# A change to a kernel

A Trainium2 kernel in Tile. Each change is traced through the code before it is run; then its result is given, and at the end why.

## The inputs

From the reference program:

~~~python
D_MODEL = 1024
BATCH = 1
SEQ = 2048
DEPTH = 1
CHUNK = 64
GMLP_BLOCK = 128
SB_QBLOCK = 128
MIX_WIDTH = D_MODEL
WIDTH_A = MIX_WIDTH // 2
WIDTH_B = MIX_WIDTH - WIDTH_A
HEAD_DIM = 64
HEADS_A = WIDTH_A // HEAD_DIM
HEADS_B = WIDTH_B // HEAD_DIM
IN_WIDTH = 3 * WIDTH_A + 4 * WIDTH_B
DEEPNORM_ALPHA = (2 * DEPTH) ** 0.25
DEEPNORM_BETA = (8 * DEPTH) ** -0.25
LN_EPS = 1e-5
kernel_name = "hybrid_gmlp_stickbreaking_deepnorm_adaln"
_first_inputs = setup_inputs
_narrow_inputs = setup_inputs
_drawn_inputs = setup_inputs
def setup_inputs(seed: int = 0) -> dict:
    key = jax.random.key(seed)
    ks = jax.random.split(key, 12)
    f32 = jnp.float32
    x = jax.random.normal(ks[0], (BATCH, SEQ, D_MODEL), f32)
    c = jax.random.normal(ks[1], (BATCH, D_MODEL), f32)
    w_ada = jax.random.normal(ks[2], (DEPTH, D_MODEL, 3 * D_MODEL), f32) * (0.1 * D_MODEL ** -0.5)
    b_ada = jax.random.normal(ks[3], (DEPTH, 3 * D_MODEL), f32) * 0.02
    w_in = jax.random.normal(ks[4], (DEPTH, D_MODEL, IN_WIDTH), f32) * D_MODEL ** -0.5
    ln_v_g = 1.0 + 0.02 * jax.random.normal(ks[5], (DEPTH, WIDTH_A), f32)
    ln_v_b = 0.02 * jax.random.normal(ks[6], (DEPTH, WIDTH_A), f32)
    w_spatial = jax.random.normal(ks[7], (DEPTH, HEADS_A, GMLP_BLOCK, GMLP_BLOCK), f32) * GMLP_BLOCK ** -0.5
    b_spatial = 1.0 + 0.02 * jax.random.normal(ks[8], (DEPTH, HEADS_A, GMLP_BLOCK), f32)
    w_out = jax.random.normal(ks[9], (DEPTH, MIX_WIDTH, D_MODEL), f32) * (MIX_WIDTH ** -0.5 * DEEPNORM_BETA)
    ln_g = 1.0 + 0.02 * jax.random.normal(ks[10], (DEPTH, D_MODEL), f32)
    ln_b = 0.02 * jax.random.normal(ks[11], (DEPTH, D_MODEL), f32)
    return {"x": x, "c": c, "w_ada": w_ada, "b_ada": b_ada, "w_in": w_in,
            "ln_v_g": ln_v_g, "ln_v_b": ln_v_b, "w_spatial": w_spatial, "b_spatial": b_spatial,
            "w_out": w_out, "ln_g": ln_g, "ln_b": ln_b}
def setup_inputs(seed=0):
    import zlib
    import numpy as np
    out = dict(_first_inputs(seed))
    spreads = {}
    factors = {'b_ada': 4.771,
     'ln_v_g': 8.0,
     'ln_v_b': 8.0,
     'b_spatial': 8.0,
     'ln_g': 2.923,
     'ln_b': 2.83}
    for name, (base, spread) in spreads.items():
        noise = np.random.default_rng([zlib.crc32(name.encode()), seed]).standard_normal(out[name].shape)
        drawn = base * np.exp(spread * noise) if base else spread * noise
        out[name] = __import__('jax').numpy.asarray(drawn.astype(out[name].dtype))
    for name, factor in factors.items():
        out[name] = (out[name] * factor).astype(out[name].dtype)
    return out
def setup_inputs(seed=0):
    out = dict(_narrow_inputs(seed))
    wider = {'ln_v_g': 6.09, 'ln_v_b': 5.61, 'b_spatial': 5.46, 'ln_g': 3.28, 'ln_b': 3.29}
    for name, times in wider.items():
        mean = out[name].mean()
        out[name] = (mean + times * (out[name] - mean)).astype(out[name].dtype)
    return out
def setup_inputs(seed=0):
    import zlib
    import numpy as np
    out = dict(_drawn_inputs(seed))
    spreads = {}
    factors = {}
    for name, (base, spread) in spreads.items():
        noise = np.random.default_rng([zlib.crc32(name.encode()), seed]).standard_normal(out[name].shape)
        drawn = base * np.exp(spread * noise) if base else spread * noise
        out[name] = __import__('jax').numpy.asarray(drawn.astype(out[name].dtype))
    for name, factor in factors.items():
        out[name] = (out[name] * factor).astype(out[name].dtype)
    return out
~~~

## The kernel

This version passes the check below.

~~~python
import math
from contextlib import ExitStack
import concourse.bass as bass
import concourse.tile as tile
from concourse import mybir
from concourse.masks import make_identity
from concourse._compat import with_exitstack
F32 = mybir.dt.float32
F32R = mybir.dt.float32r
AF = mybir.ActivationFunctionType
ALU = mybir.AluOpType
PSUM = bass.MemoryType.PSUM
DRAM = bass.MemoryType.DRAM
P = 128
D = 1024
S = 2048
NB = D // P
CH = 512
NC = S // CH
H = 8
HD = 64
WA = 512
EPS = 1e-5
ALPHA = 2.0 ** 0.25
GC2 = 1.0 / 0.044715
GSC = 2.0 * math.sqrt(2.0 / math.pi) * 0.044715
ZSC = 1.0 / math.sqrt(HD)
G_U, G_VA, G_ZA, G_Q, G_K, G_VB, G_ZB = range(7)
@with_exitstack
def layer_kernel(ctx: ExitStack, tc: tile.TileContext, x, c, w_ada, b_ada, w_in, ln_v_g, ln_v_b,
                 w_spatial, b_spatial, w_out, ln_g, ln_b, out):
    nc = tc.nc
    x = x[0]
    c = c[0]
    w_ada = w_ada[0]
    b_ada = b_ada[0]
    w_in = w_in[0]
    w_out = w_out[0]
    out = out[0]
    const = ctx.enter_context(tc.tile_pool(name="const", bufs=1))
    dram = ctx.enter_context(tc.tile_pool(name="dram", bufs=1, space=DRAM))
    k_d = [dram.tile([2, H, HD, CH], F32, name=f"k_d{i}") for i in range(NC)]
    q_d = [dram.tile([2, H, HD, CH], F32, name=f"q_d{i}") for i in range(NC)]
    v_d = [dram.tile([H, 4, P, P], F32, name=f"v_d{i}") for i in range(NC)]
    zb_d = [dram.tile([4, P, CH], F32, name=f"zb_d{i}") for i in range(NC)]
    ht_d = [dram.tile([NB, P, 2, CH], F32, name=f"ht_d{i}") for i in range(NC)]
    gm_d = [dram.tile([P, 4, WA], F32, name=f"gm_d{i}") for i in range(NC)]
    ma_d = [dram.tile([P, 2, 4, CH], F32, name=f"ma_d{i}") for i in range(NC)]
    mb_d = [dram.tile([P, 2, 4, CH], F32, name=f"mb_d{i}") for i in range(NC)]
    wo_d = dram.tile([2, 4, P, 2, 2, 512], F32, name="wo_d")
    gate_d = dram.tile([1, D], F32, name="gate_d")
    store = nc.gpsimd
    def split(hi, lo, src, eng=None, sub=None):
        if eng == "act":
            nc.scalar.copy(hi, src)
        else:
            nc.vector.tensor_copy(hi, src)
        (sub or nc.vector).tensor_tensor(lo, src, hi.bitcast(F32), op=ALU.subtract)
    mhalf = const.tile([P, 1], F32, name="mhalf")
    nc.vector.memset(mhalf, -0.5)
    def rstd(dst, var):
        nc.gpsimd.tensor_scalar(dst, var, EPS, None, op0=ALU.add)
        nc.gpsimd.tensor_tensor(dst, dst, mhalf, op=ALU.pow)
    const.tile([P, 24], F32, name="pad_left")
    ident = const.tile([P, P], F32, name="ident")
    make_identity(nc, ident)
    ones = const.tile([P, P], F32, name="ones")
    nc.vector.memset(ones, 1.0)
    zero = const.tile([P, 1], F32, name="zero")
    nc.vector.memset(zero, 0.0)
    least = const.tile([P, CH], F32, name="least")
    nc.gpsimd.memset(least, 0.0)
    nc.gpsimd.affine_select(least[:, CH - P:CH], least[:, CH - P:CH], pattern=[[-1, P]], compare_op=ALU.is_gt, fill=1.0,
                            base=0, channel_multiplier=1)
    cb = const.tile([3 * NB, P], F32, name="cb")
    nc.scalar.dma_start(cb[0:NB], c.rearrange("(b p) -> b p", p=P))
    nc.scalar.dma_start(cb[NB:3 * NB], b_ada[0:2 * D].rearrange("(b p) -> b p", p=P))
    mod_t = const.tile([P, 2 * NB], F32, name="mod_t")
    vend = const.tile([HD, H, 4 * NC], F32, name="vend")
    warm = const.tile([P, 1], F32, name="warm")
    nc.scalar.activation(warm, zero, AF.Sigmoid)
    right = ctx.enter_context(tc.tile_pool(name="right", bufs=1, side="right"))
    ps = ctx.enter_context(tc.tile_pool(name="ps", bufs=1, space=PSUM))
    def pad_right():
        right.tile([P, 56], F32, tag="pad", bufs=1, name="pad_right")
    def w4(nm, shape=(P, 2, 512), dt=F32R):
        return right.tile(list(shape), dt, tag="w", bufs=16, name=nm)
    def raw4(nm, shape=(P, 2, 512)):
        return right.tile(list(shape), F32, tag="raw", bufs=3, name=nm)
    def ht4(nm, shape=(P, 2, CH), dt=F32R):
        return right.tile(list(shape), dt, tag="ht", bufs=8, name=nm)
    def r2(nm, dt=F32, shape=(P, 512)):
        return right.tile(list(shape), dt, tag="t2", bufs=10, name=nm)
    def pj(nm, shape=(P, 512)):
        return ps.tile(list(shape), F32, tag="pj", bufs=2, name=nm)
    def tr(nm, shape=(P, 512)):
        return ps.tile(list(shape), F32, tag="tr", bufs=3, name=nm)
    def zt(nm):
        return ps.tile([P, 2, CH], F32, tag="z", bufs=1, name=nm)
    def load_w(g, b2, nm):
        raw = raw4(f"raw_{nm}_{b2}")
        nc.sync.dma_start(raw, w_in[b2 * 256:(b2 + 1) * 256, g * 512:(g + 1) * 512]
                          .rearrange("(b p) n -> p b n", p=P))
        return raw
    def room(ws, b2, nm):
        ws.append((w4(f"wh_{nm}_{b2}"), w4(f"wl_{nm}_{b2}")))
        return ws[-1]
    def quarter(ws, g, b2, nm):
        return (load_w(g, b2, nm),) + room(ws, b2, nm)
    def split_steps(ws, g, nm, ahead=1):
        raws = [load_w(g, b2, nm) for b2 in range(ahead)]
        yield
        for b2 in range(4):
            if ahead == 1 and b2 < 3:
                raws.append(load_w(g, b2 + 1, nm))
            split(*room(ws, b2, nm), raws[b2], "act")
            if ahead > 1 and b2 + ahead < 4:
                raws.append(load_w(g, b2 + ahead, nm))
            yield
    def load_ht(ci, nm):
        hts = []
        for b in range(NB):
            ht = ht4(f"ht_{nm}_{ci}_{b}")
            nc.sync.dma_start(ht.bitcast(F32), ht_d[ci][b])
            hts.append(ht)
        return hts
    def mm3(acc, hts, ws, b, m, chan):
        sl = slice(m * P, (m + 1) * P)
        wh, wl = ws[b // 2][0][:, b % 2, :], ws[b // 2][1][:, b % 2, :]
        hh, hl = hts[b][:, 0, :], hts[b][:, 1, :]
        if chan:
            trip = ((wh[:, sl], hh), (wl[:, sl], hh), (wh[:, sl], hl))
        else:
            trip = ((hh[:, sl], wh), (hh[:, sl], wl), (hl[:, sl], wh))
        for i, (l_, r_) in enumerate(trip):
            nc.tensor.matmul(acc, l_, r_, start=(b == 0 and i == 0), stop=(b == NB - 1 and i == 2))
    def project(hts, tiles, nm, first=False, last=False):
        groups = [tiles[0:2]] if first else [[t] for t in tiles[0:2]]
        groups += [[t] for t in tiles[2:-2]]
        groups += [tiles[-2:]] if last else [[t] for t in tiles[-2:]]
        for group in groups:
            accs = [pj(f"{nm}_{t[1]}_{t[2]}_{i}") for i, t in enumerate(group)]
            for b in range(NB + 2 * (len(group) - 1)):
                for i, (acc, (ws, m, chan, put)) in enumerate(zip(accs, group)):
                    if 0 <= b - 2 * i < NB:
                        mm3(acc, hts, ws, b - 2 * i, m, chan)
                        yield 648
                    if b - 2 * i == NB - 1:
                        put(acc)
    def silu(dst, src):
        nc.scalar.activation(dst, src, AF.Sigmoid)
        nc.vector.tensor_tensor(dst, src, dst, op=ALU.mult)
    def gelu(t, dst, src):
        nc.scalar.copy(dst, src)
        nc.scalar.activation(t, dst, AF.Square)
        nc.vector.scalar_tensor_tensor(t, t, GC2, dst, op0=ALU.add, op1=ALU.mult)
        nc.scalar.activation(t, t, AF.Sigmoid, scale=GSC)
        nc.vector.tensor_tensor(dst, dst, t, op=ALU.mult)
    def store_heads(t2, eng, dst, src, nm):
        hi, lo = t2(f"eh_{nm}", F32R), t2(f"el_{nm}", F32R)
        split(hi, lo, src, "act")
        for i, e in enumerate((hi, lo)):
            eng.dma_start(dst[i], e.bitcast(F32))
    def run(gen):
        for _ in gen:
            pass
    def prep_out():
        def load(b):
            raw = raw4(f"woraw_{b}", (P, D))
            nc.sync.dma_start(raw, w_out[b * P:(b + 1) * P, :])
            return raw
        gate = raw4("gate_all", (P, D))
        nc.sync.dma_start(gate, gate_d.broadcast_to([P, D]))
        raws = [load(0), load(1)]
        yield
        for b in range(NB):
            raw = raws[b]
            nc.vector.tensor_tensor(raw, raw, gate, op=ALU.mult)
            for i in range(2):
                cs = slice(i * 512, (i + 1) * 512)
                hi, lo = r2(f"woh_{b}_{i}", F32R), r2(f"wol_{b}_{i}", F32R)
                split(hi, lo, raw[:, cs], "act")
                store.dma_start(wo_d[i, b // 2][:, b % 2, 0, :], hi.bitcast(F32))
                store.dma_start(wo_d[i, b // 2][:, b % 2, 1, :], lo.bitcast(F32))
            if b + 2 < NB:
                raws.append(load(b + 2))
            yield
    kept = [None]
    def qz_chunk(ci, hts, w_q, w_z):
        def put_q(m, acc):
            store_heads(r2, store, q_d[ci].rearrange("two (m h) d s -> two m (h d) s", h=2)[:, m], acc, f"q{ci}_{m}")
        def put_z(m, acc):
            sg = r2(f"sz_{ci}_{m}")
            silu(sg, acc)
            store.dma_start(zb_d[ci][m], sg)
        tiles = [(w_q, m, True, lambda acc, m=m: put_q(m, acc)) for m in range(4)]
        tiles += [(w_z, m, True, lambda acc, m=m: put_z(m, acc)) for m in range(4)]
        yield from project(hts, tiles, f"pqz_{ci}", ci > 0, 0 < ci < NC - 1)
    with ExitStack() as sa:
        pa = sa.enter_context(tc.tile_pool(name="pa", bufs=1))
        def p2(nm, dt=F32):
            return pa.tile([P, CH], dt, tag="t2a", bufs=8, name=nm)
        vrow = pa.tile([4 * NC, 576], F32, name="vrow")
        nc.vector.memset(vrow[:, 512:576], 0.0)
        cb_ps = tr("cb_ps", (P, 3 * NB))
        nc.tensor.transpose(cb_ps, cb, ident[0:3 * NB, 0:3 * NB])
        cb_t = const.tile([P, 3 * NB], F32, name="cb_t")
        nc.vector.tensor_copy(cb_t, cb_ps)
        c_t, bada_t = cb_t[:, 0:NB], cb_t[:, NB:3 * NB]
        def hta(nm, shape=(P, 2, CH), dt=F32R):
            return pa.tile(list(shape), dt, tag="hta", bufs=8, name=nm)
        def load_x(ci, b2):
            xt = pa.tile([P, 4, 256], F32, tag="xt", bufs=4, name=f"xt_{ci}_{b2}")
            nc.sync.dma_start(xt, x[ci * CH:(ci + 1) * CH, b2 * 256:(b2 + 1) * 256]
                              .rearrange("(t p) n -> p t n", p=P))
            return xt
        def turn_x(ci, b, xt):
            tp = tr(f"xT_{ci}_{b}")
            for t in range(4):
                nc.tensor.transpose(tp[:, t * P:(t + 1) * P], xt[:, t, (b % 2) * P:(b % 2 + 1) * P], ident)
            return tp
        def hidden(ci, b, tp):
            hf = p2(f"hf_{ci}_{b}")
            nc.scalar.activation(hf, tp, AF.Identity, bias=mod_t[:, b:b + 1], scale=mod_t[:, NB + b:NB + b + 1])
            return hf, ht4(f"hta_{ci}_{b}") if ci % 2 else hta(f"hta_{ci}_{b}")
        def modulate(ci, b, tp):
            hf, ht = hidden(ci, b, tp)
            split(ht[:, 0, :], ht[:, 1, :], hf)
            if ci < NC - 1:
                nc.gpsimd.dma_start(ht_d[ci][b], ht.bitcast(F32))
            return ht
        def load_ada(b0, nb):
            rows = 4 // nb
            wts = []
            for r in range(NB // rows):
                wt = hta(f"wada_{b0}_{r}", (P, rows, 2, nb * P), F32)
                for i in range(2):
                    nc.sync.dma_start(wt[:, :, i, :], w_ada[r * rows * P:(r + 1) * rows * P,
                                                            i * D + b0 * P:i * D + (b0 + nb) * P]
                                      .rearrange("(b p) n -> p b n", p=P))
                wts += [wt[:, i] for i in range(rows)]
            return wts
        def modulation(b0, nb, wts):
            macc = p2(f"macc_{b0}")[:, 0:2 * nb * P].rearrange("p (two n) -> p two n", two=2)
            yield macc
            for b, wt in enumerate(wts):
                if b == 0:
                    nc.vector.tensor_scalar(macc, wt, c_t[:, b:b + 1], None, op0=ALU.mult)
                else:
                    nc.vector.scalar_tensor_tensor(macc, wt, c_t[:, b:b + 1], macc, op0=ALU.mult, op1=ALU.add)
                yield
        def modulation_sum(b0, nb, macc):
            mod_ps = ps.tile([P, 2 * nb], F32, tag="tr", bufs=3, name=f"mod_ps_{b0}")
            for i in range(2):
                for j in range(nb):
                    nc.tensor.matmul(mod_ps[:, i * nb + j:i * nb + j + 1], macc[:, i, j * P:(j + 1) * P],
                                     ones[:, 0:1], start=True, stop=True)
            return mod_ps
        def modulation_put(b0, nb, mod_ps):
            for i in range(2):
                cs = slice(i * NB + b0, i * NB + b0 + nb)
                nc.vector.scalar_tensor_tensor(mod_t[:, cs], mod_ps[:, i * nb:(i + 1) * nb], float(i), bada_t[:, cs],
                                               op0=ALU.add, op1=ALU.add)
        def make_gate():
            gacc = raw4("gacc", (P, D))
            def load(b):
                wt = raw4(f"wgate_{b}", (P, D))
                nc.sync.dma_start(wt, w_ada[b * P:(b + 1) * P, 2 * D:3 * D])
                return wt
            nxt = load(0)
            yield 0
            for b in range(NB):
                wt, nxt = nxt, load(b + 1) if b < NB - 1 else None
                yield 0
                if b == 0:
                    nc.vector.tensor_scalar(gacc, wt, c_t[:, 0:1], None, op0=ALU.mult)
                else:
                    nc.vector.scalar_tensor_tensor(gacc, wt, c_t[:, b:b + 1], gacc, op0=ALU.mult, op1=ALU.add)
            gate = raw4("gate", (P, D))
            bg = raw4("bgate", (P, D))
            nc.sync.dma_start(bg, b_ada[2 * D:3 * D].unsqueeze(0).broadcast_to([P, D]))
            yield 0
            for i in range(2):
                cs = slice(i * 512, (i + 1) * 512)
                gp = pj(f"gp_{i}")
                nc.tensor.matmul(gp, ones, gacc[:, cs], start=True, stop=True)
                nc.vector.scalar_tensor_tensor(gate[:, cs], gp, 1.0, bg[:, cs], op0=ALU.add, op1=ALU.add)
                yield 0
            nc.gpsimd.dma_start(gate_d, gate[0:1, :])
        def put_k(ci, m, acc):
            store_heads(p2, nc.gpsimd, k_d[ci].rearrange("two (m h) d s -> two m (h d) s", h=2)[:, m], acc, f"k{ci}_{m}")
        vraw, vstep = {}, []
        def put_v(ci, m, acc):
            b = 4 * ci + m
            vraw[b] = r2(f"vr_{b}")
            nc.scalar.copy(vraw[b], acc)
            nc.gpsimd.dma_start(vrow[b:b + 1, 0:512], vraw[b][P - 1:P, :])
            if b < 4 * NC - 1:
                shift_v(b + 1)
            if b == 0:
                shift_v(0)
        def shift_v(b):
            vs = r2(f"vsh_{b}")
            nc.gpsimd.dma_start(vs[1:P, :], vraw[b][0:P - 1, :])
            if b:
                nc.gpsimd.dma_start(vs[0:1, :], vraw[b - 1][P - 1:P, :])
            else:
                nc.gpsimd.memset(vs[0:1, :], 0.0)
            vstep.append((b, vs))
        def step_v(left):
            while len(vstep) > left:
                b, vs = vstep.pop(0)
                vt = pa.tile([P, H, 2, HD], F32R, tag="vt", bufs=2, name=f"vt_{b}")
                nc.vector.tensor_tensor(vs, vs, vraw.pop(b), op=ALU.subtract)
                split(vt[:, :, 0, :], vt[:, :, 1, :], vs.rearrange("p (h d) -> p h d", d=HD), "act")
                nc.gpsimd.dma_start(v_d[b // 4][:, b % 4].rearrange("h p e -> p h e"),
                                    vt.bitcast(F32).rearrange("p h two d -> p h (two d)"))
        def put_vend():
            tp = tr("vendT", (P, H, 4 * NC))
            for h in range(H):
                nc.tensor.transpose(tp[:, h, :], vrow[:, h * HD:h * HD + P], ident[0:4 * NC, 0:4 * NC])
            nc.scalar.copy(vend, tp[0:HD])
        w_k, w_v = [], []
        ET = mybir.EngineType
        with tc.manual_schedule(engines={ET.PE, ET.SP, ET.DVE, ET.Activation}):
            zacc = zt("acc0")
            accs = [(pj("pk_0_0"), w_k, 0, True), (pj("pk_0_1"), w_k, 1, True), (tr("pk_0_2"), w_k, 2, True),
                    (ps.tile([P, 512], F32, tag="pv", bufs=1, name="pk_0_3"), w_k, 3, True),
                    (zacc[:, 0, :], w_v, 3, False), (zacc[:, 1, :], w_v, 2, False)]
            hts = []
            pending = []
            def main(n):
                for b, (acc, ws, m, chan) in pending[0:n]:
                    mm3(acc, hts, ws, b, m, chan)
                del pending[0:n]
            def advance(k=None):
                while k is None or k > 0:
                    if next(msteps, 0) == 0:
                        return
                    k = None if k is None else k - 1
            def high(raw, hi, lo):
                nc.scalar.copy(hi, raw)
            def low(raw, hi, lo, eng):
                eng.tensor_tensor(lo, raw, hi.bitcast(F32), op=ALU.subtract)
            parts = ((0, 1), (1, 1), (2, 2), (4, 2), (6, 2))
            xts = []
            wts = load_ada(*parts[0])
            xts.append(load_x(NC - 1, 0))
            rk = quarter(w_k, G_K, 0, "k")
            rv = None
            msteps = modulation(*parts[0], wts)
            macc = next(msteps)
            advance()
            for n, (b0, nb) in enumerate(parts):
                tps = [turn_x(NC - 1, b0, xts[b0 // 2])]
                mod_ps = modulation_sum(b0, nb, macc)
                main(1)
                fresh = b0 % 2 == 0
                rk0 = rk
                if n < len(parts) - 1:
                    b1, nb1 = parts[n + 1]
                    wts = load_ada(b1, nb1)
                    if n == 0:
                        rv = quarter(w_v, G_VB, 0, "v")
                    msteps = modulation(b1, nb1, wts)
                    macc = next(msteps)
                rv0 = rv
                if fresh:
                    high(*rk0)
                modulation_put(b0, nb, mod_ps)
                if nb == 2:
                    tps.append(turn_x(NC - 1, b0 + 1, xts[b0 // 2]))
                if fresh:
                    low(*rk0, nc.vector)
                hs = []
                for i in range(nb):
                    hs.append(hidden(NC - 1, b0 + i, tps[i]))
                    nc.scalar.copy(hs[i][1][:, 0, :], hs[i][0])
                if fresh:
                    high(*rv0)
                    low(*rv0, nc.gpsimd)
                advance(3)
                for i in range(nb):
                    hf, ht = hs[i]
                    nc.vector.tensor_tensor(ht[:, 1, :], hf, ht[:, 0, :].bitcast(F32), op=ALU.subtract)
                    hts.append(ht)
                    if i < nb - 1:
                        advance(1)
                if n < len(parts) - 1 and b1 % 2 == 0:
                    xts.append(load_x(NC - 1, b1 // 2))
                    rk = quarter(w_k, G_K, b1 // 2, "k")
                    rv = quarter(w_v, G_VB, b1 // 2, "v")
                advance()
                main(len(pending))
                pending += [(b, a) for b in range(b0, b0 + nb) for a in accs]
                main(len(pending) - 6)
            main(len(pending))
        with tc.manual_schedule(engines={ET.PE, ET.SP, ET.DVE, ET.Activation}):
            xnext = [load_x(NC - 2, b2) for b2 in range(NB // 2)]
            for m in range(4):
                put_k(NC - 1, m, accs[m][0])
            for m in range(2):
                put_v(NC - 1, 3 - m, accs[4 + m][0])
            nxt, ht0 = [], hts
            gate_steps = make_gate()
            for ci in range(NC - 1, -1, -1):
                first = ci == NC - 1
                steps = [] if first else [(w_k, m, True) for m in range(4)]
                steps += [(w_v, m, False) for m in range(1 if first else 3, -1, -1)]
                atoms = len(steps) * NB
                due = [atoms - 1 - (NB - 1 - b) * (2 if first else 3) for b in range(NB)]
                xt = xnext if first else [load_x(ci - 1, b2) for b2 in range(NB // 2)] if ci else []
                if ci == NC - 2:
                    for b in range(NB):
                        nc.sync.dma_start(ht_d[NC - 1][b], ht0[b].bitcast(F32))
                for n, (ws, m, tr_) in enumerate(steps):
                    acc = pj(f"pkv_{ci}_{n}")
                    for b in range(NB):
                        mm3(acc, hts, ws, b, m, tr_)
                        while ci and len(nxt) < NB and due[len(nxt)] <= n * NB + b:
                            bb = len(nxt)
                            nxt.append(modulate(ci - 1, bb, turn_x(ci - 1, bb, xt[bb // 2])))
                    (put_k if tr_ else put_v)(ci, m, acc)
                    step_v(3 if not tr_ else 3 - n)
                    if ci < 2:
                        next(gate_steps, None)
                    if ci == 0 and n == 2:
                        w_q = []
                        w_steps = split_steps(w_q, G_Q, "q")
                    if ci == 0 and n >= 2:
                        next(w_steps, None)
                if ci:
                    hts, nxt = nxt, []
            run(gate_steps)
            run(w_steps)
            w_z = []
            w_steps = split_steps(w_z, G_ZB, "z", 2)
            for i, _ in enumerate(qz_chunk(0, hts, w_q, w_z)):
                if i in (3, 9, 17):
                    step_v(2 - (3, 9, 17).index(i))
                if i == 24:
                    put_vend()
                if i in (0, 8, 12, 20, 25):
                    next(w_steps, None)
                if i == 16:
                    hq = load_ht(1, "qz")
    pad_right()
    at = ctx.enter_context(tc.tile_pool(name="at", bufs=1))
    waiting = []
    def later(ns, gen):
        waiting.append([ns, gen])
    def gmlp_v():
        w_va = []
        run(split_steps(w_va, G_VA, "va"))
        ws = [w4(f"ws_{i}", (P, H, P)) for i in range(2)]
        ws_raw = raw4("ws_raw", (P, H, P))
        nc.sync.dma_start(ws_raw, w_spatial[0].rearrange("h i j -> i h j"))
        ws_f = raw4("ws_f", (P, H, P))
        for g in range(2):
            tp = tr(f"wsT_{g}")
            for i in range(4):
                nc.tensor.transpose(tp[:, i * P:(i + 1) * P], ws_raw[:, 4 * g + i, :], ident)
            nc.scalar.copy(ws_f[:, 4 * g:4 * g + 4, :], tp.rearrange("p (a b) -> p a b", b=P))
            yield 900
        nc.vector.memset(ws_f[64:128, :, 0:64], 0.0)
        split(ws[0], ws[1], ws_f)
        bs_t = const.tile([P, H], F32, name="bs_t")
        bs_raw = const.tile([H, P], F32, name="bs_raw")
        nc.sync.dma_start(bs_raw, b_spatial[0])
        tp = tr("bsT", (P, H))
        nc.tensor.transpose(tp, bs_raw, ident[0:H, 0:H])
        nc.vector.tensor_copy(bs_t, tp)
        yield 60
        lvgb = raw4("lvgb", (P, 2, WA))
        nc.sync.dma_start(lvgb[:, 0, :], ln_v_g.broadcast_to([P, WA]))
        nc.sync.dma_start(lvgb[:, 1, :], ln_v_b.broadcast_to([P, WA]))
        for ci in range(NC - 1, -1, -1):
            if ci < NC - 1:
                kept[0] = load_ht(ci, "va")
            hts = kept[0]
            vs = [(w4(f"vh_{ci}_{i}", (P, 4, WA // 2)), w4(f"vl_{ci}_{i}", (P, 4, WA // 2))) for i in range(2)]
            def put_v(t, acc):
                gv = r2(f"gv_{ci}_{t}")
                gelu(r2(f"gt_{ci}_{t}"), gv, acc)
                st = const.tile([P, 6], F32, tag="st6", bufs=2, name=f"st_{ci}_{t}")
                nc.vector.bn_stats(st, gv)
                mv = const.tile([P, 2], F32, tag="mv", bufs=2, name=f"mv_{ci}_{t}")
                nc.vector.bn_aggr(mv, st)
                rs = const.tile([P, 1], F32, tag="rs", bufs=2, name=f"rs_{ci}_{t}")
                rstd(rs, mv[:, 1:2])
                nc.vector.scalar_tensor_tensor(gv, gv, mv[:, 0:1], lvgb[:, 0, :], op0=ALU.subtract, op1=ALU.mult)
                nc.vector.scalar_tensor_tensor(gv, gv, rs, lvgb[:, 1, :], op0=ALU.mult, op1=ALU.add)
                for i, (vh, vl) in enumerate(vs):
                    split(vh[:, t, :], vl[:, t, :], gv[:, i * 256:(i + 1) * 256], "act", nc.gpsimd)
            za_steps = split_steps(w_za, G_ZA, "za")
            for i, ns in enumerate(project(hts, [(w_va, t, False, lambda acc, t=t: put_v(t, acc)) for t in range(4)],
                                           f"pva_{ci}", ci < NC - 1, ci > 0)):
                yield ns
                if ci == 0 and i in (17, 23, 25, 27, 29):
                    next(za_steps)
            for hp in range(H // 2):
                later(8300 + 2000 * hp, mix(ci, hp, vs[hp // 2], ws, bs_t))
    def mix(ci, hp, vs, ws, bs_t):
        mp = tr(f"mp_{ci}_{hp}", (P, 2, 4, HD))
        mx = r2(f"mx_{ci}_{hp}", F32, (P, 4, P))
        for i in range(2):
            h = 2 * hp + i
            cs = slice(h % 4 * HD, (h % 4 + 1) * HD)
            nc.tensor.matmul(mp[:, i], ws[0][:, h, :], vs[0][:, :, cs], start=True, stop=False)
            nc.tensor.matmul(mp[:, i], ws[1][:, h, :], vs[0][:, :, cs], start=False, stop=False)
            nc.tensor.matmul(mp[:, i], ws[0][:, h, :], vs[1][:, :, cs], start=False, stop=True)
        for i in range(2):
            h = 2 * hp + i
            nc.scalar.activation(mx[:, :, i * HD:(i + 1) * HD], mp[:, i], AF.Identity, bias=bs_t[:, h:h + 1])
        store.dma_start(gm_d[ci][:, :, hp * P:(hp + 1) * P], mx)
        yield 660
    def gmlp_uz():
        w_u = []
        u_steps, wo_steps = split_steps(w_u, G_U, "u"), prep_out()
        for ci in range(NC):
            hts = load_ht(ci, "uz") if ci else kept[0]
            mxs, sgs, loaded = {}, {}, {}
            def load_mx(t):
                loaded[t] = r2(f"mxl_{ci}_{t}")
                nc.sync.dma_start(loaded[t], gm_d[ci][:, t, :])
            if ci:
                load_mx(0)
            def put_u(t, acc):
                if t not in loaded:
                    load_mx(t)
                mx = loaded[t]
                if t < 3:
                    load_mx(t + 1)
                gu = r2(f"gu_{ci}_{t}")
                gelu(r2(f"gtu_{ci}_{t}"), gu, acc)
                if t in sgs:
                    nc.vector.tensor_tensor(gu, gu, sgs[t], op=ALU.mult)
                nc.vector.tensor_tensor(mx, mx, gu, op=ALU.mult)
                if t in sgs:
                    later(8000, turn_a(ci, t, mx))
                else:
                    mxs[t] = mx
            def put_za(t, acc):
                sg = r2(f"sga_{ci}_{t}")
                silu(sg, acc)
                if t not in mxs:
                    sgs[t] = sg
                    return
                nc.vector.tensor_tensor(mxs[t], mxs[t], sg, op=ALU.mult)
                later(8000, turn_a(ci, t, mxs[t]))
            u = [(w_u, t, False, lambda acc, t=t: put_u(t, acc)) for t in range(4)]
            za = [(w_za, t, False, lambda acc, t=t: put_za(t, acc)) for t in range(4)]
            tiles = za + u if ci == 0 else u + za if ci == NC - 1 else u[0:2] + za[0:2] + u[2:4] + za[2:4]
            for i, ns in enumerate(project(hts, tiles, f"puz_{ci}", ci > 0, ci < NC - 1)):
                yield ns
                if ci == 0 and i in (6, 8, 18, 25, 28):
                    next(u_steps)
                if ci == 0 and i == 36 or ci and i % 16 == 9:
                    next(wo_steps, None)
    def turn_a(ci, t, mx):
        tp = tr(f"oT_{ci}_{t}", (P, 4, P))
        for m in range(4):
            nc.tensor.transpose(tp[:, m, :], mx[:, m * P:(m + 1) * P], ident)
        oh, ol = r2(f"oh_{ci}_{t}", F32R, (P, 4, P)), r2(f"ol_{ci}_{t}", F32R, (P, 4, P))
        split(oh, ol, tp, "act")
        for i, o_ in enumerate((oh, ol)):
            store.dma_start(ma_d[ci][:, i, :, t * P:(t + 1) * P], o_.bitcast(F32))
        yield 448
    wo, w_za, lgb = [], [], []
    def out_chunk(ci):
        def load_wo(js):
            for j in js:
                w = w4(f"wo_{j}")
                nc.sync.dma_start(w.bitcast(F32), wo_d[j // 8, j % 8 // 2][:, j % 2])
                wo.append(w)
        mts, xrs, sts, early = {}, {}, {}, {}
        def load(t):
            for i in range(2):
                mt = ht4(f"mt_{ci}_{t}_{i}", (P, NB, P))
                nb = 3 if ci == NC - 1 else 4
                for j, src, k in ((0, ma_d, 4), (1, mb_d, nb)):
                    nc.sync.dma_start(mt[:, 4 * j:4 * j + k, :].bitcast(F32), src[ci][:, i, 0:k, t * P:(t + 1) * P])
                mts[t, i] = mt
            xrs[t] = raw4(f"xr_{ci}_{t}", (P, D))
            store.dma_start(xrs[t], x[ci * CH + t * P:ci * CH + (t + 1) * P, :])
            sts[t] = const.tile([P, 2, 6], F32, tag="st12", bufs=4, name=f"ost_{ci}_{t}")
            if not lgb and t == 2:
                for i, v in enumerate((ln_g, ln_b)):
                    w = ht4(f"lgb_{i}", (P, D), F32)
                    nc.sync.dma_start(w, v.broadcast_to([P, D]))
                    lgb.append(w)
        def part(t, c2, acc, blocks):
            for b in blocks:
                w = wo[8 * c2 + b]
                ms = [last[t // 2][i][:, t * P:(t + 1) * P] if ci == NC - 1 and b == NB - 1 else mts[t, i][:, b, :]
                      for i in range(2)]
                for i, (l_, r_) in enumerate(((0, 0), (0, 1), (1, 0))):
                    nc.tensor.matmul(acc, ms[l_], w[:, r_, :], start=(b == 0 and i == 0),
                                     stop=(b == NB - 1 and i == 2))
                yield 648
        def half(t, c2):
            acc, b0 = early.get((ci, t, c2)), NB - 1
            if acc is None:
                acc, b0 = pj(f"po_{ci}_{t}_{c2}"), 0
            cs = slice(c2 * 512, (c2 + 1) * 512)
            yield from part(t, c2, acc, range(b0, NB))
            nc.vector.scalar_tensor_tensor(xrs[t][:, cs], xrs[t][:, cs], ALPHA, acc, op0=ALU.mult, op1=ALU.add)
            nc.vector.bn_stats(sts[t][:, c2, :], xrs[t][:, cs])
        def norm(t):
            xr = xrs[t]
            mv = const.tile([P, 2], F32, tag="mv", bufs=2, name=f"omv_{ci}_{t}")
            nc.vector.bn_aggr(mv, sts[t])
            rs = const.tile([P, 1], F32, tag="rs", bufs=2, name=f"ors_{ci}_{t}")
            rstd(rs, mv[:, 1:2])
            rows = slice(ci * CH + t * P, ci * CH + (t + 1) * P)
            if ci < NC - 1 or t < 2:
                nb = const.tile([P, 1], F32, tag="nb", bufs=2, name=f"onb_{ci}_{t}")
                nc.vector.scalar_tensor_tensor(nb, mv[:, 0:1], -1.0, rs, op0=ALU.mult, op1=ALU.mult)
                nc.scalar.activation(xr, xr, AF.Identity, bias=nb, scale=rs)
                nc.vector.tensor_tensor(xr, xr, lgb[0], op=ALU.mult)
                nc.vector.tensor_tensor(xr, xr, lgb[1], op=ALU.add)
                (nc.sync if ci == NC - 1 else store).dma_start(out[rows, :], xr)
                return
            for cs in (slice(0, 512), slice(512, D)):
                nc.vector.scalar_tensor_tensor(xr[:, cs], xr[:, cs], mv[:, 0:1], lgb[0][:, cs],
                                               op0=ALU.subtract, op1=ALU.mult)
                nc.vector.scalar_tensor_tensor(xr[:, cs], xr[:, cs], rs, lgb[1][:, cs], op0=ALU.mult, op1=ALU.add)
                nc.sync.dma_start(out[rows, cs], xr[:, cs])
        order = [(t, c2) for t in range(4) for c2 in range(2)]
        if ci == 0:
            load_wo(range(NB))
            for t in range(3):
                load(t)
            load_wo(range(NB, 2 * NB))
            order = [(t, c2) for c2 in range(2) for t in range(3)] + order[6:]
        if ci == NC - 1:
            assert len(stored) == 3
        for t, c2 in order:
            if ci == NC - 1 and c2 == 0 and t % 2 == 0:
                assert len(stored) == 3
                load(t)
                for i in range(2):
                    early[ci, t, i] = acc = pj(f"po_{ci}_{t}_{i}")
                    yield from part(t, i, acc, range(NB - 1))
                while len(last) <= t // 2 or slot[0] <= last[t // 2][2]:
                    yield None
            if not c2 and t not in xrs:
                load(t)
            yield from half(t, c2)
            if c2:
                norm(t)
    def a2(nm, dt=F32):
        return at.tile([P, CH], dt, tag="t2", bufs=6, name=nm)
    class Head:
        def __init__(self, ci, h):
            self.k, self.v = {}, {}
            for s_ in range(ci, -1, -1):
                self.k[s_] = at.tile([P, CH], F32R, tag="ks", bufs=6, name=f"ks_{ci}_{h}_{s_}")
                for i in range(2):
                    nc.sync.dma_start(self.k[s_][i * HD:(i + 1) * HD].bitcast(F32), k_d[s_][i, h])
                if s_ == ci:
                    self.q = at.tile([P, 2, CH], F32R, tag="qt", bufs=2, name=f"qt_{ci}_{h}")
                    for i in range(2):
                        nc.sync.dma_start(self.q[i * HD:(i + 1) * HD].bitcast(F32), q_d[ci][:, h].rearrange("two d s -> d two s"))
                self.v[s_] = at.tile([P, 4, P], F32R, tag="vs", bufs=6, name=f"vs_{ci}_{h}_{s_}")
                nc.sync.dma_start(self.v[s_].bitcast(F32), v_d[s_][h].rearrange("b p e -> p b e"))
    heads, outs, zbs, last, stored = {}, {}, {}, [], []
    slot = [0]
    class Unit:
        def __init__(self, ci, h, g, s_, prev):
            self.ci, self.h, self.g, self.s, self.prev = ci, h, g, s_, prev
            self.nm = f"{ci}_{h}_{g}_{s_}"
            self.diag = s_ == ci
            self.wid = [P * (2 * g + 1), P * (2 * g + 2)] if self.diag else [CH, CH]
            self.size = sum(self.wid)
            self.rng = [(slice(j, j + 1), self.wid[j]) for j in range(2)] if self.diag else [(slice(0, 2), CH)]
            self.nkb = self.wid[1] // P
            self.j0 = [0 if (kb + 1) * P <= self.wid[0] else 1 for kb in range(self.nkb)]
        def load(self):
            if self.g == 0 and self.diag:
                heads[self.ci, self.h] = Head(self.ci, self.h)
            if self.g == 1 and self.diag and self.h % 2 == 1:
                m = self.h // 2
                zbs[self.ci, m] = a2(f"zb_{self.ci}_{m}")
                nc.sync.dma_start(zbs[self.ci, m], zb_d[self.ci][m])
        def scores(self):
            hd = heads[self.ci, self.h]
            z = zt(f"z_{self.nm}")
            for j in range(2):
                qs = slice((2 * self.g + j) * P, (2 * self.g + j + 1) * P)
                w_ = self.wid[j]
                nc.tensor.matmul(z[:, j, 0:w_], hd.q[:, 0, qs], hd.k[self.s][:, 0:w_], start=True, stop=False)
                nc.tensor.matmul(z[:, j, 0:w_], hd.q[:, 1, qs], hd.k[self.s][:, 0:w_], start=False, stop=True)
            self.kp = at.tile([P, 2, CH], F32, tag="kp", bufs=3, name=f"kp_{self.nm}")
            for js, w_ in self.rng:
                nc.scalar.activation(self.kp[:, js, 0:w_], z[:, js, 0:w_], AF.Sigmoid, scale=-ZSC)
        def remains(self):
            kp = self.kp
            for j in range(2):
                w_ = self.wid[j]
                keep = kp[:, j, 0:w_][:, ::-1]
                if self.diag:
                    nc.vector.tensor_tensor_scan(keep, keep, least[:, CH - w_:CH][:, ::-1], 1.0, op0=ALU.mult, op1=ALU.max)
                else:
                    nc.vector.tensor_tensor_scan(keep, keep, zero.broadcast_to([P, w_]), self.prev.kp[:, j, 0:1],
                                                 op0=ALU.mult, op1=ALU.add)
        def turn(self, k2):
            if k2 == 0:
                self.wt = [at.tile([P, 4, 256], F32R, tag=tag, bufs=2, name=f"{tag}_{self.nm}") for tag in ("wth", "wtl")]
            if 2 * k2 >= self.nkb:
                return
            tp = tr(f"tr_{self.nm}_{k2}", (P, 2, 256))
            for e in range(2):
                kb = 2 * k2 + e
                for j in range(self.j0[kb], 2):
                    nc.tensor.transpose(tp[:, e, j * P:(j + 1) * P], self.kp[:, j, kb * P:(kb + 1) * P], ident)
            hi, lo = (w[:, 2 * k2:2 * k2 + 2, :] for w in self.wt)
            if self.j0[2 * k2 + 1] == 0:
                split(hi, lo, tp, "act")
            else:
                split(hi[:, 0], lo[:, 0], tp[:, 0], "act")
                split(hi[:, 1, P:256], lo[:, 1, P:256], tp[:, 1, P:256], "act")
        def values(self):
            ci, h, g = self.ci, self.h, self.g
            hd = heads[ci, h]
            if self.diag:
                self.pv = ps.tile([P, 256], F32, tag="pv", bufs=1, name=f"pv_{ci}_{h}_{g}")
            else:
                self.pv = self.prev.pv
            for kb in range(self.nkb):
                cs = slice(self.j0[kb] * P, 256)
                nc.tensor.matmul(self.pv[:, cs], hd.v[self.s][:, kb, :], self.wt[0][:, kb, cs],
                                 start=self.diag and kb == 0, stop=False)
                nc.tensor.matmul(self.pv[:, cs], hd.v[self.s][:, kb, :], self.wt[1][:, kb, cs],
                                 start=False, stop=self.s == 0 and kb == self.nkb - 1)
            if self.s > 0:
                return
            m = h // 2
            if h % 2 == 0 and g == 0:
                outs[ci, m] = a2(f"ot_{ci}_{m}")
            o_t = outs[ci, m]
            hv = at.tile([HD, 256], F32, tag="hv", bufs=2, name=f"hv_{ci}_{h}_{g}")
            r0 = HD * (h % 2)
            with tc.high_priority():
                for j in range(2):
                    b = 4 * ci + 2 * g + j
                    nc.scalar.activation(hv[:, j * P:(j + 1) * P], self.pv[0:HD, j * P:(j + 1) * P], AF.Identity,
                                         bias=vend[:, h, b:b + 1])
                nc.vector.tensor_tensor(o_t[r0:r0 + HD, g * 256:(g + 1) * 256], self.pv[HD:P, :], hv, op=ALU.add)
            final = ci == NC - 1 and m == 3
            if h % 2 == 1 and g == 0 and final:
                outs["hl"] = a2("mh_last", F32R), a2("ml_last", F32R)
            if h % 2 == 1 and final:
                cs = slice(g * 256, (g + 1) * 256)
                nc.vector.tensor_tensor(o_t[:, cs], o_t[:, cs], zbs[ci, m][:, cs], op=ALU.mult)
                split(outs["hl"][0][:, cs], outs["hl"][1][:, cs], o_t[:, cs])
                last.append(outs["hl"] + (slot[0],))
            elif h % 2 == 1 and g == 1:
                nc.vector.tensor_tensor(o_t, o_t, zbs[ci, m], op=ALU.mult)
                hi, lo = a2(f"mh_{ci}_{m}", F32R), a2(f"ml_{ci}_{m}", F32R)
                split(hi, lo, o_t)
                if ci == NC - 1:
                    stored.append(m)
                store.dma_start(mb_d[ci][:, 0, m, :], hi.bitcast(F32))
                store.dma_start(mb_d[ci][:, 1, m, :], lo.bitcast(F32))
    units = []
    for ci in range(NC):
        for h in range(H):
            for g in range(2):
                prev = None
                for s_ in range(ci, -1, -1):
                    prev = Unit(ci, h, g, s_, prev)
                    units.append(prev)
    total = [sum(u.size for u in units if u.ci == ci) for ci in range(NC)]
    done = set()
    phase = ['q1']
    def pieces():
        for ci in range(1, NC):
            phase[0] = f"q{ci}"
            kept[0] = hq if ci == 1 else load_ht(ci, "qz")
            yield from qz_chunk(ci, kept[0], w_q, w_z)
            done.add(ci)
        phase[0] = "va"
        yield from gmlp_v()
        phase[0] = "uz"
        yield from gmlp_uz()
        phase[0] = "out"
        for ci in range(NC):
            yield from out_chunk(ci)
    def with_waiting(gen):
        for ns in gen:
            yield ns
            for w in waiting if ns else ():
                w[0] -= ns
            for w in [w for w in waiting if w[0] <= 0]:
                waiting.remove(w)
                yield from w[1]
    left = dict(q1=64 * 648, q2=64 * 648, q3=64 * 648, va=128 * 648 + 1800 + 16 * 660, uz=256 * 648 + 32 * 224, out=210 * 648)
    rate = dict(q1=4.1, q2=3.2, q3=3.2, va=9.0, uz=4.2, out=4.6)
    stream = with_waiting(pieces())
    debt = [0.0]
    def fill(ns):
        debt[0] += ns
        while debt[0] > 0:
            step = next(stream, None)
            if step is None:
                debt[0] = 0.0
                return
            left[phase[0]] -= step
            debt[0] -= step
    n = len(units)
    load = [0.0] * (n + 3)
    for i, u in enumerate(units):
        for d, part in ((0, 0.25), (1, 0.5), (2, 0.25)):
            load[i + d] += u.size * part if i + d < n + 3 else 0
    with tc.manual_schedule(engines={ET.PE}):
        for i in range(n + 3):
            slot[0] = i
            for u in units[0:2] if i == 0 else units[i + 1:i + 2]:
                while u.ci > 0 and u.ci not in done:
                    fill(648)
                    debt[0] = 0.0
                u.load()
            scale = 1.0 if phase[0][0] == "q" else sum(max(left[p], 0) / rate[p] for p in left) / max(sum(load[i:]), 1)
            f = load[i] * rate[phase[0]] * scale / 3 if i else 6000
            if 2 <= i < n + 2:
                units[i - 2].turn(0)
            fill(f)
            if 1 <= i < n + 1:
                units[i - 1].remains()
            if 2 <= i < n + 2:
                units[i - 2].turn(1)
            fill(f)
            if i < n:
                units[i].scores()
            fill(f)
            if 3 <= i:
                units[i - 3].values()
        slot[0] += 9
        run(stream)
_INS = ['x', 'c', 'w_ada', 'b_ada', 'w_in', 'ln_v_g', 'ln_v_b', 'w_spatial', 'b_spatial', 'w_out', 'ln_g', 'ln_b']
_OUTS = [((1, 2048, 1024), 'float32')]
def kernel(**inputs):
    import numpy as _np
    import concourse.bacc as _bacc
    import concourse.tile as _tile
    from concourse import mybir as _mybir
    from concourse.bass_utils import run_bass_kernel_spmd as _run
    nc = _bacc.Bacc("TRN2", target_bir_lowering=False, num_devices=1)
    arrays, args = {}, []
    for name in _INS:
        a = _np.ascontiguousarray(inputs[name])
        arrays[f"in_{name}_dram"] = a
        args.append(nc.dram_tensor(f"in_{name}_dram", a.shape, _mybir.dt.from_np(a.dtype), kind="ExternalInput").ap())
    for i, (shape, dtype) in enumerate(_OUTS):
        dt = _mybir.dt.from_np(_np.dtype(dtype))
        args.append(nc.dram_tensor(f"out_{i}_dram", shape, dt, kind="ExternalOutput").ap())
    with _tile.TileContext(nc) as tc:
        layer_kernel(tc, *args)
    r = _run(nc, [arrays], core_ids=[0])
    return r.results[0]["out_0_dram"]
~~~

## The check

Each version is built for the chip and then run in the instruction-level simulator with its race detector on. The run must end, and the outputs must be finite and agree with the reference within bounds. A version can fail by a data race, a semaphore race, a deadlock, NaN or inf, wrong values, a read of memory that it has not written, or a refusal by the build. The simulator fills memory that was never written with NaN and refuses most reads of bytes that still belong to an earlier tile. Tile gives a tile its slot at its first write; tiles of one tag take their slots in the order in which the code first writes them, while other ready work may be reordered; a deadlock over slots is found when the kernel is built.

## Change 1, to the kernel above

~~~diff
--- before.py
+++ after.py
@@ -489,9 +489,12 @@
                 rs = const.tile([P, 1], F32, tag="rs", bufs=2, name=f"rs_{ci}_{t}")
                 rstd(rs, mv[:, 1:2])
                 nc.vector.scalar_tensor_tensor(gv, gv, mv[:, 0:1], lvgb[:, 0, :], op0=ALU.subtract, op1=ALU.mult)
-                nc.vector.scalar_tensor_tensor(gv, gv, rs, lvgb[:, 1, :], op0=ALU.mult, op1=ALU.add)
-                for i, (vh, vl) in enumerate(vs):
-                    split(vh[:, t, :], vl[:, t, :], gv[:, i * 256:(i + 1) * 256], "act", nc.gpsimd)
+                def rest():
+                    nc.vector.scalar_tensor_tensor(gv, gv, rs, lvgb[:, 1, :], op0=ALU.mult, op1=ALU.add)
+                    for i, (vh, vl) in enumerate(vs):
+                        split(vh[:, t, :], vl[:, t, :], gv[:, i * 256:(i + 1) * 256], "act", nc.gpsimd)
+                    yield 0
+                later(648, rest())
             za_steps = split_steps(w_za, G_ZA, "za")
             for i, ns in enumerate(project(hts, [(w_va, t, False, lambda acc, t=t: put_v(t, acc)) for t in range(4)],
                                            f"pva_{ci}", ci < NC - 1, ci > 0)):
@@ -615,11 +618,19 @@
             rows = slice(ci * CH + t * P, ci * CH + (t + 1) * P)
             if ci < NC - 1 or t < 2:
                 nb = const.tile([P, 1], F32, tag="nb", bufs=2, name=f"onb_{ci}_{t}")
-                nc.vector.scalar_tensor_tensor(nb, mv[:, 0:1], -1.0, rs, op0=ALU.mult, op1=ALU.mult)
-                nc.scalar.activation(xr, xr, AF.Identity, bias=nb, scale=rs)
-                nc.vector.tensor_tensor(xr, xr, lgb[0], op=ALU.mult)
-                nc.vector.tensor_tensor(xr, xr, lgb[1], op=ALU.add)
-                (nc.sync if ci == NC - 1 else store).dma_start(out[rows, :], xr)
+                def centre():
+                    nc.vector.scalar_tensor_tensor(nb, mv[:, 0:1], -1.0, rs, op0=ALU.mult, op1=ALU.mult)
+                    yield 0
+                def scale():
+                    nc.scalar.activation(xr, xr, AF.Identity, bias=nb, scale=rs)
+                    yield 0
+                def finish():
+                    nc.vector.tensor_tensor(xr, xr, lgb[0], op=ALU.mult)
+                    nc.vector.tensor_tensor(xr, xr, lgb[1], op=ALU.add)
+                    (nc.sync if ci == NC - 1 else store).dma_start(out[rows, :], xr)
+                    yield 0
+                for steps, part_ in ((1, centre()), (2, scale()), (4, finish())):
+                    later(648 * steps, part_)
                 return
             for cs in (slice(0, 512), slice(512, D)):
                 nc.vector.scalar_tensor_tensor(xr[:, cs], xr[:, cs], mv[:, 0:1], lgb[0][:, cs],
@@ -795,6 +806,8 @@
             for w in [w for w in waiting if w[0] <= 0]:
                 waiting.remove(w)
                 yield from w[1]
+        for w in waiting:
+            yield from w[1]
     left = dict(q1=64 * 648, q2=64 * 648, q3=64 * 648, va=128 * 648 + 1800 + 16 * 660, uz=256 * 648 + 32 * 224, out=210 * 648)
     rate = dict(q1=4.1, q2=3.2, q3=3.2, va=9.0, uz=4.2, out=4.6)
     stream = with_waiting(pieces())
~~~

### Trace

1. The diff, in order.
 - `put_v` in `gmlp_v`: the second affine step and the `split` calls into `vh[:, t, :]`, `vl[:, t, :]` move into a generator `rest`, queued by `later(648, rest())`. Touches `gv` (tag `t2`), `rs`, `mv`, `lvgb`, and the `vs` tiles (tag `w`, 16 slots).
 - `norm` in `out_chunk`: four compute operations and the store move into `centre`, `scale` and `finish`, queued at 648, 1296 and 2592. Touches `nb`, `mv`, `rs`, `xr` (tag `raw`, 3 slots), `lgb`, `out`.
 - `with_waiting`: after the main generator ends, leftover entries are run.

2. Mechanism of the queue. `with_waiting` does `yield ns`, then `w[0] -= ns`, then runs entries with `w[0] <= 0`. In `project`, `yield 648` comes before `put(acc)`, so an entry queued inside `put` is created after the countdown of its own step. An entry of 648 therefore runs after the next `yield 648` of the main generator. `rest()` is a generator, so its body executes only then, and the names it reads are looked up then.

3. Names inside `rest`. `gv`, `rs`, `mv` and `t` are locals or arguments of one `put_v` call, so each generator keeps its own. `lvgb` is set once. `vs` is different: `put_v` never assigns it. It belongs to `gmlp_v`, which rebinds it in `vs = [(w4(...), w4(...)) for i in range(2)]` at each trip of `for ci in range(NC - 1, -1, -1)`. Question: is every `rest` run before that rebinding?

4. First trip, ci=3, `first=False`, `last=True`. Groups are [t0], [t1], [t2, t3]. t0 makes 8 yields, then `put_v(0)`. The following yield belongs to b=0 of t1, and `rest` runs after it with `vs` still that of ci=3. t1 behaves alike, its `rest` coming after the first yield of the last group. In that group `put_v(2)` is called at b=7, i=0, and the yield of i=1 in the same b runs its `rest`. These three land in `vh_3_*`, `vl_3_*`, slices 0 to 2.

5. Tile t3 of ci=3. `b` runs to 9, and at b=9, i=1 the last `yield 648` is followed by `put_v(3)`, which queues `rest`. `project` then ends with no further yield. The body goes on in the same resumption: four `later(8300 + 2000 * hp, mix(ci, hp, vs[hp // 2], ws, bs_t))`, then ci=2, `load_ht`, `vs = [...]` with the tiles `vh_2_*`, `vl_2_*`. Only then does the first `mm3` of ci=2 yield 648. The countdown makes the entry 0 and `rest` runs with the new `vs`. It writes `vh_2_0[:, 3, :]`, `vl_2_0[:, 3, :]`, `vh_2_1[:, 3, :]`, `vl_2_1[:, 3, :]`. Nothing writes slice 3 of the four ci=3 tiles.

6. Who reads the missing slice. The `mix` arguments are evaluated at queue time, so `mix(3, hp, ...)` holds the ci=3 tiles. It runs `nc.tensor.matmul(mp[:, i], ws[0][:, h, :], vs[0][:, :, cs], ...)`, whose moving operand has the shape [P, 4, 64]: all four slices, 3 included. The first of those reads, for hp 0, are issued about 13 steps into ci=2 (8300 / 648 rounds up to 13).

7. What bytes are there? Each `vh_3_i` is [P, 4, 256], 4096 bytes per partition, in tag `w`. `w_k` and `w_v` take 16 tiles, then `w_q` and `w_z` another 16, then `w_va` 8 and `ws` 2, before the four of ci=3. All 16 slots have had previous tenants, so slice 3, bytes 3072 to 4095, still holds an earlier weight tile. The matmul is a read of another tile's data, which the check refuses.

8. Could slots deadlock earlier? At that time `w_va` 8 + `ws` 2 + ci=3 `vs` 4 = 14. The stray `rest` first writes `vh_2_0` and `vl_2_0` in the two spare slots, then needs two more for `vh_2_1` and `vl_2_1`. Those come free when `mix` hp 0 and 1 of ci=3 finish with `vs[0]`. The mixes read ci=3 tiles only and do not depend on the stray writes. PE must first pass 13 steps of ci=2; with both `pj` banks used by t0 and t1, it needs no further `pj` tile before that. The 10 slots of `t2` hold `gv_3_3` meanwhile and leave room for `mx_3_0` and `mx_3_1`. No cycle forms here.

9. Middle and last trips. ci=2 to ci=1 and ci=1 to ci=0 repeat the rebinding for t3. At ci=0 there is no further rebinding, so that `rest` runs after the first yield of `gmlp_uz` with the right tiles. The fault occurs in three chunks of four.

10. Short lives in `rest` otherwise. `rs` and `mv` have 2 slots each; one further step passes before `rest`, while the next `put_v` is at least two steps away. Its operations keep their engines: DVE, ACT copy, GpSimd subtract, all on SBUF. This part holds.

11. The `norm` hunk. `mv`, `rs`, `nb`, `xr`, `rows` are locals of one call, `ci` is the argument of `out_chunk`, and `t` is not read in the deferred bodies. The delays 1, 2 and 4 steps keep centre, scale, finish in order. In ci=0 the calls are 8 steps apart in the c2=1 run, elsewhere 16 or more, so `nb` and `mv` with 2 slots are not outrun. `xr_0_3` needs the slot of `xr_0_0`, whose `finish` was issued long before. The new operands equal the removed ones, and Tile tracks their dependencies.

12. The tail hunk. For ci=3, tiles t=2 and t=3 take the direct path, and t=1's `finish` is due 4 steps later while t=2 still brings 48 steps. Anything left would still be run, and no queued body appends to `waiting` during that loop. A `yield 0` only makes `fill` take one more step. This closes.

13. Weighing. The late lookup of `vs` is fixed by Python order, not by scheduling, so it occurs on every build. The forecast is that the first `mix` of ci=3 reads slice 3 of `vh_3_0`, whose bytes still belong to an earlier `w` tile. Wrong values would follow only if that read were allowed.

Verdict before the run: it reads memory that it has not written, or goes out of bounds (chance of passing: 3 in 100).

### Result

The version read memory that it had not written, or went out of bounds.

~~~text
RuntimeError: Attempt to read data for sbuf tensor vh_3_0_4582 (id: 595) accessed memory that's potentially conflicting with
  - wl_z_1_1877 (line 87, id: 252)
~~~

## Trying a fix

Step 5 already found this fault. The message's `vh_3_0` is the tile whose slice 3 the stray `rest` skips, and `wl_z_1` is the earlier tenant that step 7 expected. A repair must bind `vs` when `put_v` runs.

~~~diff
--- before.py
+++ after.py
@@ -490,5 +490,5 @@
                 rstd(rs, mv[:, 1:2])
                 nc.vector.scalar_tensor_tensor(gv, gv, mv[:, 0:1], lvgb[:, 0, :], op0=ALU.subtract, op1=ALU.mult)
-                def rest():
+                def rest(vs=vs):
                     nc.vector.scalar_tensor_tensor(gv, gv, rs, lvgb[:, 1, :], op0=ALU.mult, op1=ALU.add)
                     for i, (vh, vl) in enumerate(vs):
~~~

The default is evaluated inside `put_v`, before the rebinding, so all four slices of every chunk reach their own tiles. The last `rest` of a chunk runs after 1 step, ahead of the first `mix` at 13. No tile or slot is added. The remaining risk is a fault hidden behind the first: slots of `w` or `t2` held one step longer, or the `norm` hunk, whose names are locals of one call. Both counts appear to close. Chance of passing: 90 in 100.

The patched version passed the check.

The run confirms the patch (it was not run on a chip): it cures the fault, since slice 3 of each chunk now goes to its own tiles. It adds no ordering and gives up nothing of the change; the deferred `rest` and the `norm` and tail hunks all stay. Those two hunks passed along with it and were not tested alone. No other body that the change queues reads a name that is rebound before it runs. Binding `vs` early is one cure and not, as the try has it, a must: running the last `rest` of a chunk before `vs` is rebound would also write the right tiles.

## Why change 1 failed

A Python closure looks up an enclosing name when its body runs; a default argument is evaluated when the `def` runs. Both rules come from the language. Before the change, `put_v` used `vs` at once, inside the right trip.

A chip would be harmed (not run): chunk 3 would mix in old weight bytes, chunks 2 and 1 the previous trip's tokens; chunk 0's own `rest` overwrites them before the mixes.

The trace in hindsight. The forecast was right, by the real cause; what step 3 says of `vs`, and steps 4 to 7, decided it.

Steps 1, 3 and 10 count `mv` among what `rest` touches, which is false: the operation that reads `mv[:, 0:1]` stays in `put_v`, and `rest` reads `gv`, `rs`, `lvgb`, `vs` and `t`. Nothing in the forecast rests on it.

Step 8: "PE must first pass 13 steps of ci=2" is false for freeing `vs[0]`: hp 0 needs 13, but hp 1 needs 10300 / 648, so 16. The 16 steps of the first group still precede the next `pj` tile.

Step 12: "t=2 still brings 48 steps" is false: t=2 brings 7 + 7 + 1 + 1 = 16, and t=2 with t=3 brings 32, still more than 4.

The patched version, which keeps the `norm` and tail hunks, settles the doubts of steps 11 and 12 for the check. For the slot doubt of step 8, the failing version did get past the build and into a simulated read.

To carry over. When work is moved into a deferred closure, list each name it reads from an enclosing scope and check, for every item queued and in a loop above all for the last of each trip, whether that name is rebound before the closure runs.
